# A change to a kernel

A Trainium2 kernel in Tile for eight cores. Each change is traced through the code before it is run; then its result is given, and at the end why.

## The inputs

From the reference program:

~~~python
D_MODEL = 1024
BATCH = 1
SEQ = 512
DEPTH = 2
N_EVEN = (DEPTH + 1) // 2
N_ODD = DEPTH // 2
NORM_EPS = 1e-6
D_FF = 4 * D_MODEL
LRU_WIDTH = D_MODEL // 2
LRU_BLOCKS = 8
LRU_BLOCK = LRU_WIDTH // LRU_BLOCKS
CONV_WIDTH = 4
LRU_C = 8.0
RWKV_WIDTH = D_MODEL // 2
RWKV_HEAD = 64
RWKV_HEADS = RWKV_WIDTH // RWKV_HEAD
DECAY_LORA = 64
AAA_LORA = 64
GATE_LORA = 128
RWKV_LN_EPS = 64e-5
RWKV_COLS = 3 * RWKV_WIDTH + DECAY_LORA + AAA_LORA + GATE_LORA
AB_IN = 2 * LRU_WIDTH + RWKV_COLS
RET_HEADS = 4
RET_QK = D_MODEL
RET_V = 2 * D_MODEL
RET_DK = RET_QK // RET_HEADS
RET_DV = RET_V // RET_HEADS
RET_CHUNK = 128
RET_EPS = 1e-6
ROPE_BASE = 10000.0
RET_IN = 2 * RET_QK + 2 * RET_V
kernel_name = "hybrid_rglru_rwkv7_retention_trunk"
~~~

The reference program's inputs, by name, type and shape, before any split over the cores:

~~~text
x: bfloat16 [1, 512, 1024]
norm_mix_pre: bfloat16 [2, 1024]
norm_mix_post: bfloat16 [2, 1024]
norm_ffn_pre: bfloat16 [2, 1024]
norm_ffn_post: bfloat16 [2, 1024]
ffn_w_in: bfloat16 [2, 1024, 4096]
ffn_w_out: bfloat16 [2, 4096, 1024]
ab_w_in: bfloat16 [1, 1024, 2816]
ab_w_out: bfloat16 [1, 1024, 1024]
lru_conv_w: bfloat16 [1, 4, 512]
lru_conv_b: bfloat16 [1, 512]
lru_wa: bfloat16 [1, 8, 64, 64]
lru_ba: bfloat16 [1, 512]
lru_wx: bfloat16 [1, 8, 64, 64]
lru_bx: bfloat16 [1, 512]
lru_lambda: bfloat16 [1, 512]
rwkv_mu: bfloat16 [1, 1792]
rwkv_w0: bfloat16 [1, 512]
rwkv_w2: bfloat16 [1, 64, 512]
rwkv_a0: bfloat16 [1, 512]
rwkv_a2: bfloat16 [1, 64, 512]
rwkv_g2: bfloat16 [1, 128, 512]
rwkv_k_k: bfloat16 [1, 512]
rwkv_k_a: bfloat16 [1, 512]
rwkv_r_k: bfloat16 [1, 512]
rwkv_ln_w: bfloat16 [1, 512]
rwkv_ln_b: bfloat16 [1, 512]
ret_w_in: bfloat16 [1, 1024, 6144]
ret_w_out: bfloat16 [1, 2048, 1024]
~~~

## The kernel

This version passes the check below. Parts that the changes do not touch are left out, as marked.

~~~python
import numpy as np
import concourse.bass as bass
from concourse import mybir
AF = mybir.ActivationFunctionType
OP = mybir.AluOpType
BF = mybir.dt.bfloat16
F32 = mybir.dt.float32
AX = mybir.AxisListType
RG = [list(range(8))]
ALL = ("core_a", "core_b", "hbm")
try:
    import ml_dtypes
    NPBF = ml_dtypes.bfloat16
except ImportError:
    import jax.numpy as _jnp
    NPBF = _jnp.bfloat16
def input_shard_spec():
    v = (None, ALL)
    return {
        "ffn_w_in": (None, None, ALL),
        "ffn_w_out": (None, ALL, None),
        "lru_conv_w": (None, None, ALL),
# ... lines 23 to 46 left out
    same = (s // 64) == (t // 64)
# ... lines 48 to 60 left out
def kernel(tc, ins, outs):
    nc = tc.nc
    out = outs[0]
    V, S, G, PE = nc.vector, nc.scalar, nc.gpsimd, nc.tensor
# ... lines 65 to 69 left out
    with tc.sbuf_pool(name="sb", bufs=1) as pool, tc.psum_pool(name="ps", bufs=8) as pp:
# ... lines 71 to 73 left out
        def T(shape, dt=F32, tag=None, bufs=1, main=False):
            cnt[0] += 1
            n = tag or ("t%d" % cnt[0])
            return (pool if main else cur[0]).tile(list(shape), dt, name="%s_%d" % (n, cnt[0]), tag=n, bufs=bufs)
        def P(shape=(128, 512), dt=F32):
            cnt[0] += 1
            return pp.tile(list(shape), dt, name="p%d" % cnt[0], tag="ps")
        pid = nc.sync.partition_id()
        pid_a = nc.scalar.partition_id()
        def table(name):
            tc.keep_in_program_order(nc.scalar.preload_act_table_set(name))
        LNEXP, TANH = "natural_log_exp_and_others", "exp_and_others"
# ... lines 86 to 90 left out
        MUS, MUI, MLS = cst[:, 0:128], cst[:, 128:256], cst[:, 256:384]
        EYE, NEYE, BLK = cst[:, 384:512], cst[:, 512:640], cst[:, 640:768]
        SHUP, SHDN = cst[:, 768:896], cst[:, 896:1024]
        CEN = cst[:, 1024:1152]
# ... lines 95 to 105 left out
        MR, MK, MV, MDW, MDA, MDG = 13, 14, 15, 16, 17, 18
# ... lines 107 to 117 left out
        def load_w(o, base):
            nc.sync.dma_start(out=abw[:, :, o:o + 64], in_=wsrc[:, :, bass.ds(pid * 64 + base, 64)])
# ... lines 120 to 149 left out
        def load_in(l):
            nc.sync.dma_start(out=fi[l][:], in_=ins["ffn_w_in"][l, :, :].rearrange("(k p) c -> p k c", p=128))
        def load_out(l):
            nc.sync.dma_start(out=fo[l][:], in_=ins["ffn_w_out"][l, :, :].rearrange("(k p) c -> p k c", p=128))
# ... lines 154 to 173 left out
        order.__enter__()
        def warm(n, w=512):
            pw_ = P()
            for i in range(n):
                PE.matmul(pw_[:, 0:w], ones[:], wones[:, 0:w], start=True, stop=True)
# ... lines 179 to 184 left out
        EPS, LNEPS, C15, LQ, LH, TINY = [kc[:, j:j + 1] for j in range(6)]
        warm(70, 128)
        pg = P((128, 128), BF)
        PE.transpose(pg[:, 0:64], gr[:], EYE[0:64, 0:64])
        gv = T([128, 4, 2, 8], main=True)
        V.tensor_copy(gv[:].rearrange("p a l k -> p (a l k)"), pg[:, 0:64])
        xT = T([128, 8, 515], BF)
        V.memset(xT[:, :, 0:3], 0.0)
# ... lines 193 to 197 left out
        junk2 = T([128, 1024], BF)
        warm(16, 128)
        for i in range(4):
            if i % 2 == 0:
                act(junk[:], x4[i][:], AF.Square, accum_out=ssx[:, i:i + 1])
            else:
                V.scalar_tensor_tensor(junk2[:], x4[i][:], 1.0, x4[i][:], OP.mult, OP.mult, accum_out=ssx[:, i:i + 1])
        for i in range(0, 4, 2):
# ... lines 206 to 209 left out
        for i2 in range(2):
            for q in range(4):
# ... lines 212 to 216 left out
                for k in range(2):
                    kt = q * 2 + k
                    dst = xT[:, kt, 3 + i2 * 256:3 + (i2 + 1) * 256]
                    if k == 0:
                        act(dst, px[:, k, :], AF.Copy, scale=gv[:, 0, 0, kt:kt + 1])
                    else:
                        V.tensor_scalar(dst, px[:, k, :], gv[:, 0, 0, kt:kt + 1], None, OP.mult)
        pv = P((128, 32))
        for hh in range(2):
# ... lines 226 to 229 left out
        def vc(i):
            return vec[:, i:i + 1]
# ... lines 232 to 247 left out
        def group(col):
            ps = P()
            for kt in range(8):
                for hh in range(2):
                    PE.matmul(ps[hh * 64:hh * 64 + 64, 0:259], abw[:, kt, col:col + 64],
                              xT[:, kt, hh * 256:hh * 256 + 259], start=(kt == 0), stop=(kt == 7))
            return ps
        def mix(ps, mi, dt=F32):
            t1 = T([128, 256], tag="mixt", bufs=3)
            act(t1[:], ps[:, 3:259], AF.Copy, scale=om[:, mi - MR:mi - MR + 1])
            o = T([128, 256], dt)
            V.scalar_tensor_tensor(o[:], ps[:, 2:258], vc(mi), t1[:], OP.mult, OP.add)
            return o
        def half_mm(wi, rhs):
            ps = P()
            for hh in range(2):
                hs = slice(hh * 64, hh * 64 + 64)
                PE.matmul(ps[hs, 0:256], w2[hs, wi, :], rhs[hs, :], start=True, stop=True)
            return ps
        def t2(ap):
            return ap.rearrange("p (j t) -> p j t", j=2)
# ... lines 269 to 285 left out
        L = T([128, 256])
# ... lines 287 to 368 left out
        ZR = T([128, 2, 2, 128], BF)
# ... lines 370 to 380 left out
        act(aL[:], Tr[:], AF.Exp, scale=cc[:, 1:2], bias=cc[:, 1:2])
        psg = P((128, 2, 2, 64))
        for hh in range(2):
            for j in range(2):
                PE.matmul(psg[:, hh, j, :], sdg[:, hh * 256 + j * 128:hh * 256 + (j + 1) * 128], g2[:], start=True, stop=True)
        pxo = P((128, 8, 64), BF)
        for kt in range(8):
            PE.transpose(pxo[:, kt, :], xo[:, kt * 128:(kt + 1) * 128], EYE[0:64, 0:64])
        warm(14, 128)
        pt = P((128, 3, 2, 128), BF)
        psv = P((128, 2, 128))
        for j in range(2):
            PE.matmul(psv[:, j, :], vx[:, j * 128:(j + 1) * 128], CEN, start=True, stop=True)
        def tok_t(n, src):
            for j in range(2):
                PE.transpose(pt[:, n, j, :], src[:, j * 128:(j + 1) * 128], EYE)
        tok_t(0, vx)
        warm(18, 128)
        tok_t(2, kt_)
        warm(6, 128)
        tok = T([128, 4, 2, 2, 64], BF)
        act(tok[:, 3].rearrange("p b c d -> p b (c d)"), psv[:], AF.Copy)
        act(h[:], pxo[:], AF.Copy)
        MLB = MLS.unsqueeze(1).to_broadcast([128, 2, 128])
        BT = T([128, 2, 2, 2, 128], BF)
        KT = T([128, 2, 2, 2, 128], BF)
        A0_ = T([128, 2, 2, 128], BF)
        psB, psK, psA = [P((128, 2, 2, 128)) for _ in range(2)], [P((128, 2, 2, 128)) for _ in range(2)], [P((128, 2, 128)) for _ in range(2)]
        def pair_mm(dst, lhs, rhs):
            for j in range(2):
                for hh in range(2):
                    hs = slice(hh * 64, hh * 64 + 64)
                    js = slice(j * 128, j * 128 + 128)
                    PE.matmul(dst[hh][:, j], lhs(hs, js, j), rhs(hs, js, j), start=True, stop=True)
        pair_mm(psB, lambda hs, js, j: bt[hs, js], lambda hs, js, j: ZR[hs, j, :, :])
        pair_mm(psA, lambda hs, js, j: ZR[hs, j, 0, :], lambda hs, js, j: bt[hs, js])
        pair_mm(psK, lambda hs, js, j: kt_[hs, js], lambda hs, js, j: ZR[hs, j, :, :])
        tok_t(1, bt)
        order.__exit__(None, None, None)
        order = tc.manual_schedule(engines={mybir.EngineType.Activation, mybir.EngineType.PE, mybir.EngineType.DVE})
        order.__enter__()
        MUB = MUS.unsqueeze(1).to_broadcast([128, 2, 128])
        MIB = MUI.unsqueeze(1).to_broadcast([128, 2, 128])
        for hh in range(2):
            V.tensor_tensor(BT[:, hh, :, 0, :], psB[hh][:, :, 0, :], MUB, OP.mult)
            V.tensor_tensor(A0_[:, hh], psA[hh][:], MLB, OP.mult)
        for hh in range(2):
            V.tensor_tensor(KT[:, hh, :, 0, :], psK[hh][:, :, 0, :], MUB, OP.mult)
        raw = junk2[:].rearrange("p (a b c d) -> p a b c d", a=2, b=2, c=2)
        for hh in range(2):
            act(raw[:, 0, hh], psB[hh][:, :, 1, :], AF.Copy)
        psX = [P((128, 2, 128)) for _ in range(2)]
        X = [T([128, 2, 128], BF, tag="X%d" % hh, bufs=2) for hh in range(2)]
        A = {(hh, j): (BT[:, hh, j, 0, :], A0_[:, hh, j]) for hh in range(2) for j in range(2)}
        levels = [A]
        def square(p, order_, engines):
            if len(levels) < p + 2:
                levels.append({})
            for hh, j in order_:
                at, an = levels[p][hh, j]
                pn = P((128, 2, 128))
                n = 2 if p < 4 else 1
                PE.matmul(pn[:, 0, :], an, at, start=True, stop=True)
                if n == 2:
                    PE.matmul(pn[:, 1, :], at, an, start=True, stop=True)
                t = T([128, 2, 128], BF, tag="pow%d%d" % (hh, j), bufs=3)
                if engines[hh, j]:
                    act(t[:, 0:n], pn[:, 0:n], AF.Copy)
                else:
                    V.tensor_copy(t[:, 0:n], pn[:, 0:n])
                levels[p + 1][hh, j] = (t[:, 0, :], t[:, 1, :])
        def evac_x(hh, on_act=True):
            t = T([128, 2, 128], BF, tag="X%d" % hh, bufs=2)
            if on_act:
                act(t[:], psX[hh][:], AF.Copy)
            else:
                V.tensor_copy(t[:], psX[hh][:])
            X[hh] = t
        def apply(p):
            for hh in range(2):
                for j in range(2):
                    PE.matmul(psX[hh][:, j, :], levels[p][hh, j][0], X[hh][:, j], start=False, stop=True, skip_group_check=True)
        X = [None, None]
        HJ = [(0, 0), (0, 1), (1, 0), (1, 1)]
        HJ2 = [(0, 1), (0, 0), (1, 1), (1, 0)]
        on_hh = {k: k[0] == 0 for k in HJ}
        on_j = {k: k[1] == 0 for k in HJ}
        for hh in range(2):
            hs = slice(hh * 64, hh * 64 + 64)
            for j in range(2):
                PE.matmul(psX[hh][:, j, 0:64], ZR[hs, j, 0, :], NEYE[hs, hh * 64:hh * 64 + 64], start=(j == 0), stop=True, skip_group_check=True)
        square(0, HJ, on_hh)
        for hh in range(2):
            act(raw[:, 1, hh], psK[hh][:, :, 1, :], AF.Copy)
        warm(4, 128)
        for hh in range(2):
            for j in range(2):
                PE.matmul(psX[hh][:, j, 64:128], KT[:, hh, j, 0, :], tok[:, 3, j, hh, :], start=False, stop=True, skip_group_check=True)
        square(1, HJ[0:2], on_j)
        evac_x(0)
        square(1, HJ[2:4], on_j)
        evac_x(1)
        V.tensor_copy(tok[:, 0:3].rearrange("p a b c d -> p (a b c d)"), pt[:].rearrange("p a b c -> p (a b c)"))
        act(la[:], la[:], AF.Exp, scale=0.5, bias=LQ)
        dr = T([128, 256])
        G.tensor_tensor(dr[:], la[:], iu[:], OP.mult)
        G.tensor_tensor(BT[:, 0, :, 1, :], raw[:, 0, 0], MIB, OP.mult)
        G.tensor_tensor(BT[:, 1, :, 1, :], raw[:, 0, 1], MIB, OP.mult)
        apply(0)
        evac_x(0)
        evac_x(1)
        psb = P((128, 2, 2))
        for j in range(2):
            PE.matmul(psb[:, j, :], rkb[:, j * 128:(j + 1) * 128], BLK[:, 0:128:64], start=True, stop=True)
        square(2, HJ2, on_j)
        bon = T([128, 2, 2])
        V.tensor_copy(bon[:], psb[:])
        bv = T([128, 2, 2, 64])
        G.tensor_tensor(bv[:], tok[:, 0].rearrange("p j h c -> p h j c"),
                        bon[:].rearrange("p j h -> p h j").unsqueeze(3).to_broadcast([128, 2, 2, 64]), OP.mult)
        G.tensor_tensor(bv[:].rearrange("p h j c -> p (h j) c"), bv[:].rearrange("p h j c -> p (h j) c"),
                        lnwb[:, 1, :].unsqueeze(1).to_broadcast([128, 4, 64]), OP.add)
        D = T([128, 4])
        dd = T([128, 4])
        V.tensor_tensor(dd[:, 1:4], Lm[:, 1:4], Lm[:, 0:3], OP.subtract)
        le = T([128, 2], F32)
        V.tensor_tensor(le[:, 0:1], L[:, 255:256], Lm[:, 3:4], OP.subtract)
        leh = T([128, 2], BF)
        V.tensor_copy(leh[:, 0:1], le[:, 0:1])
        V.tensor_tensor(le[:, 1:2], le[:, 0:1], leh[:, 0:1], OP.subtract)
        V.tensor_copy(leh[:, 1:2], le[:, 1:2])
        apply(1)
        G.tensor_tensor(KT[:, 0, :, 1, :], raw[:, 1, 0], MIB, OP.mult)
        G.tensor_tensor(KT[:, 1, :, 1, :], raw[:, 1, 1], MIB, OP.mult)
        evac_x(0)
        evac_x(1, False)
        pl = P()
        PE.matmul(pl[:, 0:1], SHUP, leh[:, 0:1], start=True, stop=False)
        PE.matmul(pl[:, 0:1], SHUP, leh[:, 1:2], start=False, stop=True)
        square(3, HJ2, on_j)
        V.tensor_tensor(dd[:, 0:1], pl[:, 0:1], Lm[:, 0:1], OP.add)
        act(D[:], dd[:], AF.Exp)
        gw = T([128, 2, 2, 64])
        V.tensor_tensor(gw[:].rearrange("p h j c -> p (h j) c"), psg[:].rearrange("p h j c -> p (h j) c"),
                        lnwb[:, 0, :].unsqueeze(1).to_broadcast([128, 4, 64]), OP.mult)
        apply(2)
        evac_x(0)
        evac_x(1)
        square(4, HJ2, on_j)
        hl = T([128, 256])
        V.tensor_tensor_scan(hl[0:64, :], aL[0:64, :], dr[0:64, :], 0.0, OP.mult, OP.add)
        hb_ = T([128, 2], BF)
        hb32 = T([128, 1])
        V.memset(hb_[64:128, :], 0.0)
        V.tensor_copy(hb_[0:64, 0:1], hl[0:64, 255:256])
        V.tensor_tensor(hb32[0:64, :], hl[0:64, 255:256], hb_[0:64, 0:1], OP.subtract)
        V.tensor_copy(hb_[0:64, 1:2], hb32[0:64, :])
        apply(3)
        gb = T([128, 2, 2, 64], BF)
        p0f = pay0[:].rearrange("p s t -> p (s t)")
        psM = [P((128, 4, 64)) for _ in range(2)]
        psN = [P((128, 4, 64)) for _ in range(2)]
        psY = [P((128, 2, 64)) for _ in range(2)]
        psY = {(0, 0): psY[0][:, 0, :], (0, 1): psY[0][:, 1, :], (1, 0): psY[1][:, 0, :]}
        fresh = set()
        def chunk(c):
            ch = c % 2
            return c // 4, (c // 2) % 2, ch, slice(ch * 64, ch * 64 + 64), slice((c // 4) * 64, (c // 4) * 64 + 64)
        def pre_n(c):
            hh, j, ch, ts_, sh = chunk(c)
            d = c + 1
            new = (ch, d // 4) not in fresh
            fresh.add((ch, d // 4))
            PE.matmul(psN[ch][chunk(d)[4], d % 4, :], tok[ts_, 2, j, hh, :], tok[ts_, 3, j, hh, :], start=new, stop=False, skip_group_check=True)
        def pre_m(c):
            hh, j, ch, ts_, sh = chunk(c)
            PE.matmul(psM[ch][sh, c % 4, :], EYE[ts_, ts_], EYE[ts_, ts_], start=(c in (1, 2, 4, 5)), stop=False, skip_group_check=True)
        def pre_y(hh, j):
            PE.matmul(psY[hh, j], KT[:, hh, j, 1, :], tok[:, 3, j, hh, :], start=(hh, j) != (0, 1), stop=False, skip_group_check=True)
        evac_x(0)
        evac_x(1)
        V.tensor_tensor(gb[:], psg[:], bv[:], OP.mult)
        for c in range(7):
            pre_n(c)
        apply(4)
        evac_x(0)
        evac_x(1)
        pse = P()
        PE.matmul(pse[:, 0:1], SHUP, hb_[:, 0:1], start=True, stop=False)
        PE.matmul(pse[:, 0:1], SHUP, hb_[:, 1:2], start=False, stop=True)
        hi = T([128, 1])
        V.tensor_copy(hi[64:128, :], pse[64:128, 0:1])
        V.tensor_tensor_scan(hl[64:128, :], aL[64:128, :], dr[64:128, :], hi[64:128, 0:1], OP.mult, OP.add)
        yab = T([128, 256], BF)
        G.tensor_tensor(yab[:], hl[:], gel[:], OP.mult)
        G.tensor_copy(p0f[0:64, 0:256], yab[0:64, :])
        rD = T([128, 2, 128])
        def jc(ap):
            return ap.rearrange("p j (c t) -> p j c t", c=2)
        G.tensor_tensor(jc(rD[:]), jc(ZR[:, :, 1, :]), D[:].rearrange("p (j c) -> p j c", c=2).unsqueeze(3).to_broadcast([128, 2, 2, 64]), OP.mult)
        for c in range(1, 7):
            pre_m(c)
        for k in ((0, 0), (0, 1), (1, 0)):
            pre_y(*k)
        apply(5)
        evac_x(0)
        evac_x(1, False)
        MT = T([128, 4, 64], BF)
        St = T([128, 4, 64], BF)
        def map_n(c):
            hh, j, ch, ts_, sh = chunk(c)
            d = c + 1
            PE.matmul(psN[ch][chunk(d)[4], d % 4, :], tok[ts_, 1, j, hh, :], X[hh][ts_, j, 64:128], start=False, stop=(c == 0), skip_group_check=True)
        def map_m(c):
            hh, j, ch, ts_, sh = chunk(c)
            PE.matmul(psM[ch][sh, c % 4, :], X[hh][ts_, j, 0:64], tok[ts_, 1, j, hh, :], start=False, stop=True, skip_group_check=True)
        def mt(*cs):
            for c in cs:
                hh, j, ch, ts_, sh = chunk(c)
                V.tensor_scalar(MT[sh, c % 4, :], psM[ch][sh, c % 4, :], D[sh, c % 4:c % 4 + 1], None, OP.mult)
        def step(c):
            hh, j, ch, ts_, sh = chunk(c)
            dh, d = chunk(c + 1)[4], c + 1
            if c > 0:
                PE.matmul(psN[ch][dh, d % 4, :], MT[sh, c % 4, :], St[sh, c % 4, :], start=False, stop=True, skip_group_check=True)
            act(St[dh, d % 4, :], psN[ch][dh, d % 4, :], AF.Copy)
        psE = P((128, 2, 128))
        ET = T([128, 2, 128], BF)
        def e_mm():
            for j in range(2):
                for hh in range(2):
                    hs = slice(hh * 64, hh * 64 + 64)
                    PE.matmul(psE[hs, j, :], X[hh][:, j, 0:64], BT[:, hh, j, 1, :], start=True, stop=True)
        def e_out():
            for q in (1, 2, 3, 0):
                ts_ = slice((q % 2) * 64, (q % 2) * 64 + 64)
                V.scalar_tensor_tensor(ET[:, q // 2, ts_], psE[:, q // 2, ts_], D[:, q:q + 1], rD[:, q // 2, ts_], OP.mult, OP.add)
        def y_mm(hh, j):
            PE.matmul(psY[hh, j], BT[:, hh, j, 1, :], X[hh][:, j, 64:128], start=False, stop=True, skip_group_check=True)
        def state_y(c):
            hh, j, ch, ts_, hs = chunk(c)
            PE.matmul(psY[hh, j][ts_, :], ET[hs, j, ts_], St[hs, c % 4, :], start=False, stop=True, skip_group_check=True)
        yv = T([128, 2, 2])
        ysq = T([128, 2, 2, 64])
        yt = T([128, 2, 2, 64], BF)
        def fin_sq(hh, j):
            act(ysq[:, hh, j, :], psY[hh, j], AF.Square, accum_out=yv[:, hh, j:j + 1])
        def fin_n(hh, j0, j1):
            act(yv[:, hh, j0:j1], yv[:, hh, j0:j1], AF.Ln, scale=1.0 / 64, bias=LNEPS)
            act(yv[:, hh, j0:j1], yv[:, hh, j0:j1], AF.Exp, scale=-0.5)
            for j in range(j0, j1):
                V.scalar_tensor_tensor(yt[:, hh, j, :], psY[hh, j], yv[:, hh, j:j + 1], gw[:, hh, j, :], OP.mult, OP.mult)
        def gb_mm(ps, hh, js):
            for i, j in enumerate(js):
                PE.matmul(ps[64:128, i * 128:(i + 1) * 128], gb[:, hh, j, :], EYE, start=(i == 0), stop=False, skip_group_check=True)
        def fin_t(ps, hh, js):
            n = len(js) * 128
            for i, j in enumerate(js):
                PE.matmul(ps[64:128, i * 128:(i + 1) * 128], yt[:, hh, j, :], EYE, start=False, stop=True, skip_group_check=True)
            c0 = hh * 256 + js[0] * 128
            V.tensor_copy(p0f[64:128, c0:c0 + n], ps[64:128, 0:n])
        map_n(0)
        step(0)
        map_n(1)
        map_m(1)
        map_m(3)
        mt(1)
        map_n(2)
        map_m(2)
        mt(2)
        warm(1, 128)
        step(1)
        for c in (3, 4, 5, 6):
            map_n(c)
        e_mm()
        mt(3)
        e_out()
        step(2)
        for c in (4, 6, 5):
            map_m(c)
        y_mm(0, 0)
        y_mm(0, 1)
        warm(2, 128)
        step(3)
        mt(4, 5, 6)
        state_y(1)
        state_y(2)
        psY[1, 1] = P((128, 64))[:]
        pre_y(1, 1)
        y_mm(1, 0)
        y_mm(1, 1)
        warm(2, 128)
        step(4)
        state_y(3)
        fin_sq(0, 0)
        fin_sq(0, 1)
        psh = P()
        PE.matmul(psh[:, 0:256], SHDN, yab[:], start=True, stop=True)
        warm(2, 128)
        step(5)
        state_y(4)
        fin_n(0, 0, 2)
        pyt = [P((128, 256)) for _ in range(3)]
        gb_mm(pyt[0], 0, (0, 1))
        gb_mm(pyt[1], 1, (0,))
        warm(1, 128)
        step(6)
        state_y(5)
        fin_sq(1, 0)
        act(p0f[0:64, 256:512], psh[0:64, 0:256], AF.Copy)
        gb_mm(pyt[2], 1, (1,))
        warm(2, 128)
        state_y(6)
        state_y(7)
        fin_sq(1, 1)
        fin_n(1, 0, 2)
        fin_t(pyt[0], 0, (0, 1))
        warm(14, 128)
        fin_t(pyt[1], 1, (0,))
        fin_t(pyt[2], 1, (1,))
        def a2a(dst, src):
            with tc.collective(replica_groups=RG, shared_outs=[dst], sems=1) as co:
                (recv,) = co.sems
                inc = co.remote_dma_broadcast_einops(dst, src, remote_sem=recv, rearrange="R P S F -> S P R F")
                co.wait_inc(recv, inc, acquire=[dst])
        def allgather(*pairs):
            dsts = [d for d, _ in pairs]
            with tc.collective(replica_groups=RG, shared_outs=dsts, sems=len(pairs)) as co:
                incs = [co.remote_dma_broadcast_einops(d, s, remote_sem=sem, repeat="R P F -> S P R F")
                        for (d, s), sem in zip(pairs, co.sems)]
                for d, sem, inc in zip(dsts, co.sems, incs):
                    co.wait_inc(sem, inc, acquire=[d])
        class Exchange:
            def __init__(self, dsts):
                self.dsts = dsts
                self.cm = tc.collective(replica_groups=RG, shared_outs=dsts, sems=len(dsts))
                self.co = self.cm.__enter__()
                self.sems = list(self.co.sems)
                self.inc = {}
            def a2a(self, i, src):
                self.inc[i] = self.co.remote_dma_broadcast_einops(self.dsts[i], src, remote_sem=self.sems[i], rearrange="R P S F -> S P R F")
            def ag(self, i, src):
                self.inc[i] = self.co.remote_dma_broadcast_einops(self.dsts[i], src, remote_sem=self.sems[i], repeat="R P F -> S P R F")
            def wait(self):
                for i, inc in self.inc.items():
                    self.co.wait_inc(self.sems[i], inc, acquire=[self.dsts[i]])
                self.cm.__exit__(None, None, None)
        def flat(ap):
            return ap.rearrange("p k t -> p (k t)")
        def bc(g, n):
            return g.unsqueeze(2).to_broadcast([128, g.shape[1], n])
        def rowb(r, k):
            return r.unsqueeze(1).to_broadcast([128, k, r.shape[1]])
        HV = [slice(0, 4), slice(4, 8)]
        HT = [slice(0, 32), slice(32, 64)]
        def hg_old(g):
            o = T([128, 8, 64], F32, tag="hgo", bufs=1)
            G.tensor_tensor(o[:], h[:], bc(g, 64), OP.mult)
            return o
        def rstd(ps, w, sl=None):
            r = T([128, w], F32, tag="r%d" % w, bufs=2)
            act(r[:], ps, AF.Ln, scale=1.0 / 1024, bias=EPS)
            act(r[:], r[:], AF.Exp, scale=-0.5)
            return r
        def post_send(pm, gpost, l, hgo):
            gg = T([128, 8], F32, tag="gg", bufs=2)
            V.tensor_tensor(gg[:], gpost, gv[:, 2, l, :], OP.mult)
            ps = P((128, 64))
            tg = T([128, 8, 64], F32, tag="tg0", bufs=1)
            for q in range(2):
                sq = T([128, 4, 64], BF, tag="sq%d" % q, bufs=2)
                act(sq[:], pm[q][:], AF.Square)
                V.tensor_tensor(tg[:, HV[q], :], pm[q][:], bc(gg[:, HV[q]], 64), OP.mult)
                for k in range(4):
                    PE.matmul(ps[:], ones[:], sq[:, k, :], start=(q == 0 and k == 0), stop=(q == 1 and k == 3))
            r = rstd(ps[:], 64)
            pairs, hT = [], []
            for q in range(2):
                V.tensor_tensor(tg[:, :, HT[q]], tg[:, :, HT[q]], rowb(r[:, HT[q]], 8), OP.mult)
                hg = T([128, 8, 32], BF, tag="hg%d" % q, bufs=2)
                V.tensor_tensor(hg[:], tg[:, :, HT[q]], hgo[:, :, HT[q]], OP.add)
                d = T([128, 8, 8, 32], BF, tag="hT%d" % q, bufs=2)
                hT.append(d)
                pairs.append((d[:].rearrange("p r k t -> p r (k t)"), flat(hg[:])))
            allgather(*pairs)
            for q in range(2):
                t = T([128, 4, 64], F32, tag="pt", bufs=2)
                V.tensor_tensor(t[:], pm[q][:], bc(gpost[:, HV[q]], 64), OP.mult)
                V.tensor_tensor(t[:], t[:], rowb(r[:], 4), OP.mult)
                V.tensor_tensor(h[:, HV[q], :], h[:, HV[q], :], t[:], OP.add)
            return hT
        class FFN:
            def __init__(self, l, hT):
                self.l, self.hT = l, hT
                self.hid = [T([128, 4, 256], BF, tag="hid%d" % q) for q in range(2)]
                self.pm = [None, None]
                self.rc = [[], []]
            def inp(self, q, mts):
                for mt in mts:
                    pb = P((128, 256))
                    for kt in range(8):
                        PE.matmul(pb[:].rearrange("p (r t) -> p r t", r=8), fi[self.l][:, kt, mt * 128:(mt + 1) * 128], self.hT[q][:, :, kt, :],
                                  start=(kt == 0), stop=(kt == 7))
                    rl = T([128, 256], BF, tag="rl", bufs=2)
                    act(rl[:], pb[:], AF.Relu)
                    V.tensor_tensor(self.hid[q][:, mt, :], rl[:], rl[:], OP.mult)
            def epsrow(self):
                ps = P((128, 64))
                for q in range(2):
                    sq = T([128, 4, 64], BF, tag="sq%d" % q, bufs=2)
                    act(sq[:], h[:, HV[q], :], AF.Square)
                    for k in range(4):
                        PE.matmul(ps[:], ones[:], sq[:, k, :], start=(q == 0 and k == 0), stop=(q == 1 and k == 3))
                ex = T([1, 64], F32, tag="ex", bufs=2)
                V.tensor_scalar(ex[:], ps[0:1, :], 1.0 / 1024, 1e-6, OP.mult, OP.add)
                V.scalar_tensor_tensor(ex[:], ex[:], 1024e-6, ex[:], OP.mult, OP.mult)
                self.ex = T([1, 2, 64], BF, tag="exs", bufs=2)
                V.tensor_copy(self.ex[:, 0, :], ex[:])
                V.tensor_tensor(self.ex[:, 1, :], ex[:], self.ex[:, 0, :], OP.subtract)
            def out(self, q, pairs, sends=None):
                l, hid = self.l, self.hid[q]
                for pr_ in pairs:
                    if pr_ % 2 == 0:
                        self.pay = T([128, 8, 4, 32], BF, tag="pay%d%d" % (q, pr_ // 2))
                    po = P((128, 2, 256))
                    for kt in range(4):
                        for c in range(2):
                            ct = pr_ * 2 + c
                            PE.matmul(po[:, c, :], fo[l][:, kt, ct * 128:(ct + 1) * 128], hid[:, kt, :],
                                      start=(kt == 0 and c == 0), stop=(kt == 3), skip_group_check=True)
                    src = po[:].rearrange("p c (s t) -> p c s t", s=8)
                    dst = self.pay[:, :, (pr_ % 2) * 2:(pr_ % 2) * 2 + 2, :].rearrange("p s c t -> p c s t")
                    if pr_ % 2 == 0:
                        act(dst, src, AF.Copy)
                    else:
                        V.tensor_copy(dst, src)
                        src = self.pay[:].rearrange("p s c t -> p s (c t)")
                        if sends is None:
                            rc = T([128, 8, 4, 32], BF, tag="rcv%d%d" % (q, pr_ // 2))
                            a2a(rc[:].rearrange("p r c t -> p r (c t)"), src)
                            self.rc[q].append(rc)
                        else:
                            sends(pr_ // 2, src)
            def exchange(self, extra):
                self.rc[1] = [T([128, 8, 4, 32], BF, tag="rcv1%d" % i) for i in range(2)]
                return Exchange([rc[:].rearrange("p r c t -> p r (c t)") for rc in self.rc[1]] + [extra])
            def sum(self, q):
                pm = P((128, 8, 32))
                for i, rc in enumerate(self.rc[q]):
                    for rr in range(8):
                        PE.matmul(pm[:, HV[i], :], EYE, rc[:, rr, :, :], start=(i == 0 and rr == 0), stop=(rr == 7), skip_group_check=True)
                self.pm[q] = pm
            def sq1(self, q, gpost):
                self.s1 = T([128, 8, 32], BF, tag="s1", bufs=2)
                act(self.s1[:], self.pm[q][:], AF.Square)
                self.t = T([128, 8, 32], F32, tag="pt", bufs=2)
                V.tensor_tensor(self.t[:], self.pm[q][:], bc(gpost, 32), OP.mult)
            def mm1(self, q):
                ps = P((128, 32))
                for i in range(2):
                    PE.matmul(ps[:], ones[0:1, :], self.ex[:, i, HT[q]], start=(i == 0), stop=False)
                for k in range(8):
                    PE.matmul(ps[:], ones[:], self.s1[:, k, :], start=False, stop=(k == 7))
                r = T([128, 32], F32, tag="r32", bufs=2)
                act(r[:], ps[:], AF.Ln, scale=1.0 / 1024)
                act(r[:], r[:], AF.Exp, scale=-0.5)
                V.tensor_tensor(self.t[:], self.t[:], rowb(r[:], 8), OP.mult)
        def ret_sq(q):
            s2 = T([128, 8, 32], BF, tag="s1", bufs=2)
            act(s2[:], h[:, :, HT[q]], AF.Square)
            hg1 = T([128, 8, 32], F32, tag="pt", bufs=2)
            V.tensor_tensor(hg1[:], h[:, :, HT[q]], bc(gv[:, 0, 1, :], 32), OP.mult)
            return s2, hg1
        def ret_mm(q, s2, hg1):
            ps = P((128, 32))
            for k in range(8):
                PE.matmul(ps[:], ones[:], s2[:, k, :], start=(k == 0), stop=(k == 7))
            r1 = rstd(ps[:], 32)
            hn = T([128, 8, 32], BF, tag="hg%d" % q, bufs=2)
            V.tensor_tensor(hn[:], hg1[:], rowb(r1[:], 8), OP.mult)
            return hn
        def recv_h(q):
            return T([128, 8, 8, 32], BF, tag="hT%d" % q, bufs=2)
        def rkt(d):
            return d[:].rearrange("p r k t -> p r (k t)")
        m0_cm.__exit__(None, None, None)
        m1_cm = tc.sbuf_pool(name="m1", bufs=1, reuse_waits="tile")
        cur[0] = m1_cm.__enter__()
        rc0 = T([128, 8, 64], BF)
        a2a(rc0[:], pay0[:])
        hgo = hg_old(gv[:, 2, 0, :])
        warm(24, 128)
        pm0 = [P((128, 4, 64)) for _ in range(2)]
        for ct in range(8):
            for r in range(8):
                PE.matmul(pm0[ct // 4][:, ct % 4, :], abo[:, r, ct * 128:(ct + 1) * 128], rc0[:, r, :], start=(ct % 4 == 0 and r == 0), stop=(r == 7), skip_group_check=True)
        V.tensor_copy(fi[1][0:1, 0, 0:1], rc0[0:1, 0, 0:1])
        load_in(1)
        hT = post_send(pm0, gv[:, 1, 0, :], 0, hgo)
        warm(10)
        F = FFN(0, hT)
        V.tensor_copy(fo[1][0:1, 0, 0:1], hT[1][0:1, 0, 0, 0:1])
        load_out(1)
        F.inp(0, range(4))
        F.epsrow()
        F.out(0, range(4))
        F.inp(1, range(3))
        F.sum(0)
        F.sq1(0, gv[:, 3, 0, :])
        F.inp(1, [3])
        F.mm1(0)
        V.tensor_tensor(h[:, :, HT[0]], h[:, :, HT[0]], F.t[:], OP.add)
        hT1 = [recv_h(0), None]
        X = F.exchange(rkt(hT1[0]))
        F.out(1, [0])
        s2 = ret_sq(0)
        F.out(1, [1], X.a2a)
        X.ag(2, flat(ret_mm(0, *s2)[:]))
        F.out(1, [2, 3], X.a2a)
        X.wait()
        cosb, sinb = rot[:, 0, :], rot[:, 1, :]
        q_, k_ = T([128, 2, 512], BF), T([128, 2, 512], BF)
        vt = T([128, 2, 2, 256], BF)
        sg = T([128, 2, 512], BF)
        def feat(w, q, pm=None, ts=(0, 1)):
            pm = pm or P((128, 2, 256))
            for t in ts:
                for kt in range(8):
                    PE.matmul(pm[:, t, :].rearrange("p (r t) -> p r t", r=8), rw[:, kt, w, t * 128:(t + 1) * 128], hT1[q][:, :, kt, :],
                              start=(kt == 0 and t == 0), stop=(kt == 7), skip_group_check=True)
            return pm
        def rotary(pm, q, o):
            cs = slice(q * 256, q * 256 + 256)
            s = T([128, 2, 256], BF, tag="rs", bufs=2)
            act(s[:], pm[:], AF.Copy)
            mc = T([128, 2, 256], BF, tag="rmc", bufs=1)
            ms = T([128, 2, 256], BF, tag="rms", bufs=1)
            V.tensor_tensor(mc[:], s[:], rowb(cosb[:, cs], 2), OP.mult)
            V.tensor_tensor(ms[:], s[:], rowb(sinb[:, cs], 2), OP.mult)
            V.tensor_tensor(o[:, 0, cs], mc[:, 0, :], ms[:, 1, :], OP.subtract)
            V.tensor_tensor(o[:, 1, cs], mc[:, 1, :], ms[:, 0, :], OP.add)
        def vfeat(q, pv_, g):
            for kt in range(8):
                for u in range(4):
                    PE.matmul(pv_[u * 32:u * 32 + 32, g, :], hT1[q][:, g * 4 + u, kt, :], rw[:, kt, 2, :], start=(kt == 0), stop=(kt == 7),
                              skip_group_check=True, tile_position=(0, u * 32))
        def gate(pm, q):
            cs = slice(q * 256, q * 256 + 256)
            tg = T([128, 2, 256], F32, tag="tg", bufs=2)
            act(tg[:], pm[:], AF.Tanh, scale=0.5)
            V.scalar_tensor_tensor(sg[:, :, cs], tg[:], 1.0, pm[:], OP.add, OP.mult)
        pq = feat(0, 0)
        rotary(pq, 0, q_)
        F.sum(1)
        F.sq1(1, gv[:, 3, 0, :])
        pk_ = feat(1, 0, ts=(0,))
        F.mm1(1)
        V.tensor_tensor(h[:, :, HT[1]], h[:, :, HT[1]], F.t[:], OP.add)
        s2 = ret_sq(1)
        feat(1, 0, pk_, (1,))
        pv_ = P((128, 2, 256))
        vfeat(0, pv_, 0)
        hn = ret_mm(1, *s2)
        hT1[1] = recv_h(1)
        allgather((rkt(hT1[1]), flat(hn[:])))
        table(TANH)
        hgo = hg_old(gv[:, 2, 1, :])
        rotary(pk_, 0, k_)
        vfeat(0, pv_, 1)
        pgt = feat(3, 0)
        act(vt[:, 0], pv_[:], AF.Copy)
        gate(pgt, 0)
        pq = feat(0, 1)
        rotary(pq, 1, q_)
        pk_ = feat(1, 1)
        rotary(pk_, 1, k_)
        pv_ = P((128, 2, 256))
        vfeat(1, pv_, 0)
        pgt = feat(3, 1)
        gate(pgt, 1)
        table(LNEXP)
        vfeat(1, pv_, 1)
        act(vt[:, 1], pv_[:], AF.Copy)
        def own(ap, g):
            return ap.rearrange("p (h o) -> p h o", h=2)[:, :, g * 128:(g + 1) * 128]
        blocks = [(0, 0), (1, 0), (0, 1), (1, 1)]
        st = T([128, 4, 512], BF)
        for b, (hj, gj) in enumerate(blocks):
            pss = P()
            js = slice(hj * 256 + gj * 128, hj * 256 + gj * 128 + 128)
            n = 512 if gj == 0 else 256
            for t in range(2):
                PE.matmul(pss[:, 0:n], k_[:, t, js], q_[:, t, :] if gj == 0 else own(q_[:, t, :], 1), start=(t == 0), stop=(t == 1))
            V.tensor_tensor(st[:, b, 0:n].rearrange("p (h o) -> p h o", h=2), pss[:, 0:n].rearrange("p (h o) -> p h o", h=2),
                            dmk[:, 1 - hj:3 - hj, 0:n // 2], OP.mult)
        pay1 = T([128, 8, 3, 2, 32], BF)
        ysqb = T([128, 2, 512], BF)
        pys = [P(), P()]
        pst = P()
        def grp(ap, g):
            return ap.rearrange("p (h r t) -> p r h t", h=2, r=8)[:, g * 4:g * 4 + 4]
        for b, (hj, gj) in enumerate(blocks):
            for t in range(2):
                o = pys[t][:] if gj == 0 else own(pys[t][:], 1)
                rhs = st[:, b, :] if gj == 0 else st[:, b, 0:256].rearrange("p (h o) -> p h o", h=2)
                PE.matmul(o, vt[:, hj, gj, t * 128:(t + 1) * 128], rhs, start=(b == 0), stop=(b == 3), skip_group_check=True)
            if b % 2 == 1:
                g = gj
                for t in range(2):
                    act(own(ysqb[:, t, :], g), own(pys[t][:], g), AF.Square)
                    V.tensor_tensor(pay1[:, g * 4:g * 4 + 4, t], grp(pys[t][:], g), grp(sg[:, t, :], g), OP.mult)
        for g in range(2):
            for t in range(2):
                PE.matmul(own(pst[:], g), ones[:], own(ysqb[:, t, :], g), start=(g == 0 and t == 0), stop=(t == 1), skip_group_check=True)
            act(pay1[:, g * 4:g * 4 + 4, 2], grp(pst[:], g), AF.Copy)
        rc1 = T([128, 8, 3, 64], BF)
        a2a(rc1[:].rearrange("p r d t -> p r (d t)"), pay1[:].rearrange("p s d h t -> p s (d h t)"))
        warm(12)
        rs = T([128, 4, 64])
        rc1h = rc1[:].rearrange("p (h u) d t -> p h u d t", u=2)
        yn = T([128, 4, 2, 2, 64], BF)
        for hp in range(2):
            hs = slice(hp * 2, hp * 2 + 2)
            V.tensor_tensor(rs[:, hs], rc1h[:, hs, 0, 2, :], rc1h[:, hs, 1, 2, :], OP.add)
            act(rs[:, hs], rs[:, hs], AF.Ln, scale=1.0 / 512, bias=EPS)
            act(rs[:, hs], rs[:, hs], AF.Exp, scale=-0.5, bias=LH)
        for hp in range(2):
            hs = slice(hp * 2, hp * 2 + 2)
            for u in range(2):
                V.tensor_tensor(yn[:, hs, u], rc1h[:, hs, u, 0:2, :], rs[:, hs, :].unsqueeze(2).to_broadcast([128, 2, 2, 64]), OP.mult)
        pm1 = [P((128, 4, 64)) for _ in range(2)]
        for kh in range(2):
            for ct in range(8):
                for k in range(8):
                    kt = kh * 8 + k
                    PE.matmul(pm1[ct // 4][:, ct % 4, :], ro[:, kt, ct * 128:(ct + 1) * 128], yn[:, kt // 4, (kt // 2) % 2, kt % 2, :],
                              start=(kt == 0 and ct % 4 == 0), stop=(kt == 15), skip_group_check=True)
        hT = post_send(pm1, gv[:, 1, 1, :], 1, hgo)
        warm(10)
        F = FFN(1, hT)
        F.inp(0, range(4))
# ... lines 1022 to 1024 left out
        F.sum(0)
        F.sq1(0, gv[:, 3, 1, :])
        F.inp(1, [3])
        F.mm1(0)
        outv = out[0].rearrange("(r h t) (k c) -> h k t r c", h=2, t=32, k=4)
        def finish(q):
            hb = T([128, 8, 32], BF, tag="hb", bufs=2)
            V.tensor_tensor(hb[:], h[:, :, HT[q]], F.t[:], OP.add)
            return hb
        def rows_out(q, hb):
            pf = P((128, 256), BF)
            for k in range(8):
                ps_ = slice((k // 2) * 32, (k // 2) * 32 + 32)
                PE.transpose(pf[ps_, (k % 2) * 128:(k % 2) * 128 + 128], hb[:, k, :], EYE, tile_position=(0, (k // 2) * 32))
            of = T([128, 256], BF, tag="of%d" % q)
            act(of[:], pf[:], AF.Copy)
            return of
        og = [T([128, 8, 256], BF, tag="og%d" % q) for q in range(2)]
        def store(q):
            for k in range(4):
                nc.sync.dma_start(out=outv[q, k], in_=og[q][k * 32:k * 32 + 32, :, :])
        X = F.exchange(og[0][:])
# ... lines 1047 to 1052 left out
        F.sum(1)
        F.sq1(1, gv[:, 3, 1, :])
        F.mm1(1)
        of = rows_out(1, finish(1))
# ... lines 1057 to 1061 left out
~~~

## The check

Each version is built for the chip and then run in the instruction-level simulator with its race detector on. The run must end, and the outputs must be finite and agree with the reference within bounds. A version can fail by a data race, a semaphore race, a deadlock, NaN or inf, wrong values, a read of memory that it has not written, or a refusal by the build. The simulator fills memory that was never written with NaN and refuses most reads of bytes that still belong to an earlier tile. Tile gives a tile its slot at its first write; tiles of one tag take their slots in the order in which the code first writes them, while other ready work may be reordered; a deadlock over slots is found when the kernel is built.

## Change 1, to the kernel above

~~~diff
--- before.py
+++ after.py
@@ -510,6 +510,7 @@
         V.tensor_tensor(le[:, 1:2], le[:, 0:1], leh[:, 0:1], OP.subtract)
         V.tensor_copy(leh[:, 1:2], le[:, 1:2])
         apply(1)
+        warm(6, 128)
         G.tensor_tensor(KT[:, 0, :, 1, :], raw[:, 1, 0], MIB, OP.mult)
         G.tensor_tensor(KT[:, 1, :, 1, :], raw[:, 1, 1], MIB, OP.mult)
         evac_x(0)
@@ -562,12 +563,14 @@
         V.tensor_tensor(gb[:], psg[:], bv[:], OP.mult)
         for c in range(7):
             pre_n(c)
+        warm(4, 128)
         apply(4)
         evac_x(0)
         evac_x(1)
         pse = P()
         PE.matmul(pse[:, 0:1], SHUP, hb_[:, 0:1], start=True, stop=False)
         PE.matmul(pse[:, 0:1], SHUP, hb_[:, 1:2], start=False, stop=True)
+        warm(5, 128)
         hi = T([128, 1])
         V.tensor_copy(hi[64:128, :], pse[64:128, 0:1])
         V.tensor_tensor_scan(hl[64:128, :], aL[64:128, :], dr[64:128, :], hi[64:128, 0:1], OP.mult, OP.add)
@@ -641,17 +644,17 @@
             V.tensor_copy(p0f[64:128, c0:c0 + n], ps[64:128, 0:n])
         map_n(0)
         step(0)
-        map_n(1)
+        for c in (1, 3, 5):
+            map_n(c)
         map_m(1)
         map_m(3)
         mt(1)
         map_n(2)
         map_m(2)
         mt(2)
-        warm(1, 128)
         step(1)
-        for c in (3, 4, 5, 6):
-            map_n(c)
+        map_n(4)
+        map_n(6)
         e_mm()
         mt(3)
         e_out()
@@ -660,7 +663,7 @@
             map_m(c)
         y_mm(0, 0)
         y_mm(0, 1)
-        warm(2, 128)
+        warm(3, 128)
         step(3)
         mt(4, 5, 6)
         state_y(1)
@@ -669,33 +672,33 @@
         pre_y(1, 1)
         y_mm(1, 0)
         y_mm(1, 1)
-        warm(2, 128)
+        warm(3, 128)
         step(4)
         state_y(3)
         fin_sq(0, 0)
         fin_sq(0, 1)
         psh = P()
         PE.matmul(psh[:, 0:256], SHDN, yab[:], start=True, stop=True)
-        warm(2, 128)
+        warm(3, 128)
         step(5)
         state_y(4)
         fin_n(0, 0, 2)
         pyt = [P((128, 256)) for _ in range(3)]
         gb_mm(pyt[0], 0, (0, 1))
         gb_mm(pyt[1], 1, (0,))
-        warm(1, 128)
+        warm(3, 128)
         step(6)
         state_y(5)
         fin_sq(1, 0)
         act(p0f[0:64, 256:512], psh[0:64, 0:256], AF.Copy)
         gb_mm(pyt[2], 1, (1,))
-        warm(2, 128)
+        warm(3, 128)
         state_y(6)
         state_y(7)
         fin_sq(1, 1)
         fin_n(1, 0, 2)
         fin_t(pyt[0], 0, (0, 1))
-        warm(14, 128)
+        warm(10, 128)
         fin_t(pyt[1], 1, (0,))
         fin_t(pyt[2], 1, (1,))
         def a2a(dst, src):
@@ -742,7 +745,7 @@
             act(r[:], ps, AF.Ln, scale=1.0 / 1024, bias=EPS)
             act(r[:], r[:], AF.Exp, scale=-0.5)
             return r
-        def post_send(pm, gpost, l, hgo):
+        def post_send(pm, gpost, l, hgo, hgt=None):
             gg = T([128, 8], F32, tag="gg", bufs=2)
             V.tensor_tensor(gg[:], gpost, gv[:, 2, l, :], OP.mult)
             ps = P((128, 64))
@@ -757,7 +760,7 @@
             pairs, hT = [], []
             for q in range(2):
                 V.tensor_tensor(tg[:, :, HT[q]], tg[:, :, HT[q]], rowb(r[:, HT[q]], 8), OP.mult)
-                hg = T([128, 8, 32], BF, tag="hg%d" % q, bufs=2)
+                hg = hgt[q] if hgt else T([128, 8, 32], BF, tag="hg%d" % q, bufs=2)
                 V.tensor_tensor(hg[:], tg[:, :, HT[q]], hgo[:, :, HT[q]], OP.add)
                 d = T([128, 8, 8, 32], BF, tag="hT%d" % q, bufs=2)
                 hT.append(d)
@@ -867,6 +870,9 @@
         m1_cm = tc.sbuf_pool(name="m1", bufs=1, reuse_waits="tile")
         cur[0] = m1_cm.__enter__()
         rc0 = T([128, 8, 64], BF)
+        hgt = [T([128, 8, 32], BF, tag="hg%d" % q, bufs=2) for q in range(2)]
+        for q in range(2):
+            V.memset(hgt[q][:, 0, 0:1], 0.0)
         a2a(rc0[:], pay0[:])
         hgo = hg_old(gv[:, 2, 0, :])
         warm(24, 128)
@@ -876,7 +882,7 @@
                 PE.matmul(pm0[ct // 4][:, ct % 4, :], abo[:, r, ct * 128:(ct + 1) * 128], rc0[:, r, :], start=(ct % 4 == 0 and r == 0), stop=(r == 7), skip_group_check=True)
         V.tensor_copy(fi[1][0:1, 0, 0:1], rc0[0:1, 0, 0:1])
         load_in(1)
-        hT = post_send(pm0, gv[:, 1, 0, :], 0, hgo)
+        hT = post_send(pm0, gv[:, 1, 0, :], 0, hgo, hgt)
         warm(10)
         F = FFN(0, hT)
         V.tensor_copy(fo[1][0:1, 0, 0:1], hT[1][0:1, 0, 0, 0:1])
~~~

### Trace

1. The hunks in order.
 - `warm(6, 128)` after `apply(1)`: one more tag `ps` tile, PE only.
 - `warm(4, 128)` after the `pre_n` loop, and `warm(5, 128)` after the `pse` matmuls: two more `ps` tiles.
 - `map_n(3)` and `map_n(5)` move before `step(1)`, `warm(1, 128)` is removed, and `map_n(4)`, `map_n(6)` stay after `step(1)`: banks `psN[0]`, `psN[1]`.
 - Six existing warm counts change (2→3 five times, counting 1→3 once among them separately, and 14→10): same tiles, other trip counts.
 - `post_send` gains `hgt=None`, and `hg` is `hgt[q]` when given: tags `hg0`, `hg1`.
 - `hgt` is made after `rc0`, one column is memset on the Vector engine before `a2a`, and the first `post_send` call receives it.

2. Correction to the fourth line of step 1: 2→3 occurs four times (before `step(3)`, `step(4)`, `step(5)`, `state_y(6)`), 1→3 once (before `step(6)`), 14→10 once. Each call still makes one `P()` tile of 128×512 fp32, which is 2048 bytes, one bank. The trip count changes no slot.

3. First new warm. Does a bank exist for it? The pool has `bufs=8`. Across this point live `psg` (read later by `gw` and `gb`) and two `psX` banks: 3. `pt` was last read by the copy into `tok[:, 0:3]`, and `psb` by the copy into `bon`, both issued earlier. The four `pn` tiles of `square(2, HJ2, on_j)` have their copies issued before `apply(1)`. With the warm tile the count that must be held is 4 of 8. A slot it may need is freed only by earlier instructions, so no cycle arises among the printed tiles.

4. Second new warm. After seven `pre_n` calls the held banks are `psX`×2 and `psN`×2; `psg` was last read by `V.tensor_tensor(gb[:], psg[:], bv[:], OP.mult)` above. `psM` and `psY` were named by `P()` but not written yet, so they have no slot. The warm makes 5.

5. Third new warm, the tightest. Held: `psX`×2, `psN`×2, `pse`, warm: 6. Then `pre_m(1)` takes `psM[1]` and `pre_m(2)` takes `psM[0]`: 8. `pre_y(0, 0)` needs a ninth unless one is free. Could this lock? The warm tile has no reader and ends with its fifth matmul; `pse` ends at `V.tensor_copy(hi[64:128, :], pse[64:128, 0:1])`. Both precede `pre_y` in the code. That copy needs only the `pse` matmuls, which precede `pre_m` on PE. So `psY[0]` and `psY[1]` take those two slots, and 2+2+2+2 = 8 holds until `evac_x` after `apply(5)` frees `psX`.

6. Later slots. Removing the warm before `step(1)` lowers demand: `psN`, `psM`, `psY` are 6 and `psE` is 7. The remaining warms stand where they stood, so the sequence of first writes after `psE` is unchanged.

7. Warm operands and neighbours. `PE.matmul(pw_[:, 0:w], ones[:], wones[:, 0:w], start=True, stop=True)` with w=128 uses the same operands as earlier calls, and each warm writes its own bank. `start=True` clears written-bits only in that bank. The Trainium skill's PSUM page states that the zero region of a starting matmul is the bank holding its output, in the quadrants written, so open groups in `psX` and `psN` keep their bits. A bank that Scalar or Vector just read gets its reuse wait from Tile.

8. The `map_n` reorder, run by hand. `chunk(1)`: hh=0, j=0, ch=1, d=2, output `psN[1][0:64, 2]`. `chunk(3)`: hh=0, j=1, ch=1, d=4, output `psN[1][64:128, 0]`. `chunk(5)`: hh=1, j=0, ch=1, d=6, output `psN[1][64:128, 2]`. All are distinct blocks. The seeds came from `pre_n(1)` (starting for key (1,0)), `pre_n(3)` (starting for (1,1)) and `pre_n(5)` (not starting), all before `apply(4)`. The adds use `start=False`, so no bits are cleared. Coverage is 0, 1, 3, 5, 2, 4, 6: each of seven once.

9. Are the operands ready? `map_n(5)` reads `X[1]`, written by `evac_x(1, False)` on Vector after `apply(5)`. It now may wait on Vector sooner, but neither that copy nor the Vector work written before it needs PE work behind `map_n(5)`, so this is delay and not a cycle. `tok[:, 1]` was copied long before. `step(1)` uses `psN[1][0:64, 2]` after `map_n(1)`; `step(3)` and `step(5)` follow `map_n(3)` and `map_n(5)`; `step(4)` and `step(6)` follow `map_n(4)` and `map_n(6)`; `step(2)` follows `map_n(2)`. Every sum is complete before its `act(St[...])`.

10. Row tiles in one bank. Might two PE row tiles write `psN[1]` together? The PSUM page warns of a collision for two TensorE writes from different row tiles into one bank × quadrant. `map_n(1, 3, 5)` all take rows 64:128, so they agree. `step(1)` takes rows 0:64 and writes `psN[1][0:64]`; the last earlier write to those quadrants, `map_n(1)`, is separated by six other matmuls and by the wait on `MT`, which Vector makes from `psM[1]` after `map_m(1)`. The later `map_n(3)`, `map_n(5)` write quadrants 64:128 instead. The old order put `map_n(3)` directly behind `step(1)`; now `map_n(4)` stands there and writes `psN[0]`. The adjacency is looser.

11. `hgt` tiles. In `m1`, the sequence for tag `hg0` is `hgt[0]`, `ret_mm(0)`, then the second `post_send`; for `hg1` likewise with `ret_mm(1)`. With `bufs=2` the third use takes the first slot after its collective has read it. Shape 128×8×32 bf16 is 512 bytes per partition, as before; no tag is added.

12. Is every byte of `hgt` written before the send? The memset covers one element per partition only, but `V.tensor_tensor(hg[:], tg[:, :, HT[q]], hgo[:, :, HT[q]], OP.add)` writes all 256 before `allgather` reads `flat(hg[:])`. Both writes touch a tracked tile on Vector.

13. Does the early memset wait on something behind it? It claims space of the closed `m0` pool, so it waits for tiles there whose readers are printed or left out above the exit. `pay0` is still read by `a2a(rc0[:], pay0[:])`; its allocation is left out, and the passing code already reads it past that exit. Nothing printed makes an `m0` reader depend on this memset. If `rc0`'s address shifts because `hgt` is written first, all eight cores run the same program, and `shared_outs=[dst]` names the tile to the collective.

14. Second call: `post_send(pm1, gv[:, 1, 1, :], 1, hgo)` leaves `hgt=None` and takes the `T(...)` branch. A list of two tiles is truthy, so the first call takes the given tiles.

15. Weighing. No fault follows from the printed lines. The riskiest new access is the warm after `pse`, just before eight banks are needed; it closes because `warm` has no reader and `V.tensor_copy(hi[64:128, :], pse[64:128, 0:1])` frees `pse` without needing `pre_y`. Left over is the unseen layout of `m0` under the early memset. The expectation is a run that ends with matching values.

Verdict before the run: it passes the check (chance of passing: 85 in 100).

### Result

The version passed the check.

## Why change 1 passed

A near version deadlocked:

~~~text
concourse.bass_interp.DeadlockException: Deadlock detected!
Tile p220_1006 (needed by I-1007, InstMatmult from kernel.py::178) is waiting for a slot of tag 'ps' of pool 'ps' (bufs=8); all of that tag's slots are held by p137_760, p138_761, p205_955, p206_956, p207_957, p208_958, p209_959, p210_960.
If the tiles on a line above must be live at the same time, raise bufs= for their tag or give some of them another tag.
Core 0, ins I-1008, InstMatmult from kernel.py::178 deadlocked waiting for instruction I-1007, InstMatmult from kernel.py::178 to start in instruction I-1008
[cut]
~~~

From that version to this one:

~~~diff
--- before.py
+++ after.py
@@ -571,4 +571,5 @@
         PE.matmul(pse[:, 0:1], SHUP, hb_[:, 0:1], start=True, stop=False)
         PE.matmul(pse[:, 0:1], SHUP, hb_[:, 1:2], start=False, stop=True)
+        warm(5, 128)
         hi = T([128, 1])
         V.tensor_copy(hi[64:128, :], pse[64:128, 0:1])
@@ -585,7 +586,5 @@
         for k in ((0, 0), (0, 1), (1, 0)):
             pre_y(*k)
-        warm(3, 128)
         apply(5)
-        warm(4, 128)
         evac_x(0)
         evac_x(1, False)
~~~

The rule comes from the code and the message: `pp` has `bufs=8`, and under `tc.manual_schedule` PE issues in written order.

The tightest stretch runs from the last `pre_y` to the `evac_x` calls after `apply(5)`. There `psX`, `psN`, `psM` and `psY` hold two slots each, all eight. `psX` is freed only by those `evac_x` calls, which wait for `apply(5)` on PE. A new `ps` tile first written by PE between the last `pre_y` and `apply(5)` can therefore never get a slot, since `apply(5)` stands behind it on PE.

The near version put `warm(3, 128)` between `pre_y(*k)` and `apply(5)`. Its message names p220_1006, needed by a matmul of `warm`, and eight holders. Counting `cnt` on from p205 to p210, which are `psM`, `psN` and `psY` in order of creation, gives 220 for that warm's tile. Counting back, `psM[0]` is the 68th name after `psX[0]`, so p137 and p138 are `psX`. Its later `warm(4, 128)` sat between `apply(5)` and the `evac_x` calls in written order; not run that far.

This version places `warm(5, 128)` directly after the `pse` matmuls. Its tile has no reader, and `V.tensor_copy(hi[64:128, :], pse[64:128, 0:1])` releases `pse` without needing any later PE work, so both slots are free for `psY`. After `pre_y`, `apply(5)` comes at once with no new tile.

On a chip. No chip run of this version is shown, and a pass in the simulator leaves that open.

The trace in hindsight. The forecast was right. Step 5 decided it: it counted `psX`, `psN`, `pse` and the warm tile as 6, then `psM` as 8, and gave the two slots freed by the warm and `pse` to `psY`, with `psX` held until the `evac_x` calls after `apply(5)`. The near version's eight holders match that count. Step 1 is false in "2→3 five times": it is four times, as step 2 sets right. Step 13 rested on left-out lines for the layout of `m0` and the allocation of `pay0`; the pass settles that doubt for the simulator.

To carry over. When filler matmuls that take their own PSUM tile are added to an engine kept in program order, count the live slots of the tag at each insertion, and check that no slot needed there is freed only by work that waits for instructions of that engine behind the insertion.
